# A change to a kernel

A Trainium2 kernel in raw Bass. Each change is traced through the code before it is run; then its result is given, and at the end why.

## The inputs

From the reference program:

~~~python
D_MODEL = 1024
BATCH = 1
SEQ = 128
DEPTH = 2
DEC_BATCH = 1
DEC_SEQ = 512
PAST_LEN = 128
GRID_W = 64
POS_BASE = 10000.0
EPS = 1e-6
A_HEADS = 4
A_DK = 128
A_DV = 128
A_DIM = A_HEADS * A_DV
SHORT_CONV = 7
CHUNK = 64
B_CH = D_MODEL // 2
B_CONV = 31
MIX_WIDTH = A_DIM + B_CH
P_AB = 4 * A_DIM + 4 * A_HEADS + 2 * B_CH
C_GROUPS = 8
PEER_HEADS = 8
PEER_KEYS = 128
PEER_N = PEER_KEYS * PEER_KEYS
PEER_DK = 128
PEER_TOPK = 16
PEER_BLOCK = 128
kernel_name = 'hybrid_deltanet_conformer_fnet_peer_diffusion_step'
F32 = jnp.float32
_drawn_inputs = setup_inputs
def setup_inputs(seed: int = 0) -> dict:
    key = jax.random.key(seed)
    ks = jax.random.split(key, 32)
    ne = (DEPTH + 1) // 2
    no = DEPTH // 2
    nrm = lambda i, shape, scale: jax.random.normal(ks[i], shape, F32) * scale
    dt = jnp.exp(jax.random.uniform(ks[12], (ne, 2, A_HEADS), F32, math.log(1e-3), math.log(0.1)))
    return {
        'x_prompt': nrm(0, (BATCH, SEQ, D_MODEL), 1.0),
        'x_sample': nrm(1, (DEC_BATCH, DEC_SEQ, D_MODEL), 1.0),
        'state_delta': nrm(2, (DEC_BATCH, ne, 2, A_HEADS, A_DK, A_DV), 0.1),
        'c': nrm(3, (DEC_BATCH, D_MODEL), 1.0),
        'c_ctx': nrm(4, (D_MODEL,), 1.0),
        'ada_w': nrm(5, (DEPTH, D_MODEL, 6 * D_MODEL), 0.5 * D_MODEL ** -0.5),
        'ada_b': nrm(6, (DEPTH, 6 * D_MODEL), 0.02),
        'norm1_g': 1.0 + nrm(7, (DEPTH, D_MODEL), 0.02),
        'norm2_g': 1.0 + nrm(8, (DEPTH, D_MODEL), 0.02),
        'w_in_ab': nrm(9, (ne, D_MODEL, P_AB), D_MODEL ** -0.5),
        'conv_qkv_w': nrm(10, (ne, SHORT_CONV, 3 * A_DIM), SHORT_CONV ** -0.5),
        'a_log': jnp.log(jax.random.uniform(ks[11], (ne, 2, A_HEADS), F32, 1.0, 16.0)),
        'dt_bias': dt + jnp.log(-jnp.expm1(-dt)),
        'delta_norm_g': 1.0 + nrm(13, (ne, A_DV), 0.02),
        'conf_dw_w': nrm(14, (ne, B_CONV, B_CH), B_CONV ** -0.5),
        'conf_dw_b': nrm(15, (ne, B_CH), 0.02),
        'conf_ln_g': 1.0 + nrm(16, (ne, B_CH), 0.02),
        'conf_ln_b': nrm(17, (ne, B_CH), 0.02),
        'w_out_ab': nrm(18, (ne, MIX_WIDTH, D_MODEL), MIX_WIDTH ** -0.5),
        'w_out_c': nrm(19, (no, D_MODEL, D_MODEL), D_MODEL ** -0.5),
        'peer_wq': nrm(20, (DEPTH, D_MODEL, PEER_HEADS * 2 * PEER_DK), D_MODEL ** -0.5),
        'peer_k1': nrm(21, (DEPTH, PEER_HEADS, PEER_KEYS, PEER_DK), PEER_DK ** -0.5),
        'peer_k2': nrm(22, (DEPTH, PEER_HEADS, PEER_KEYS, PEER_DK), PEER_DK ** -0.5),
        'peer_u': nrm(23, (DEPTH, PEER_N, D_MODEL), D_MODEL ** -0.5),
        'peer_v': nrm(24, (DEPTH, PEER_N, D_MODEL), 0.5),
        'final_norm_g': 1.0 + nrm(25, (D_MODEL,), 0.02),
    }
def setup_inputs(seed=0):
    import zlib
    import numpy as np
    out = dict(_drawn_inputs(seed))
    spreads = {}
    factors = {'state_delta': 5.589,
     'norm2_g': 19.276,
     'delta_norm_g': 75.809,
     'conf_dw_b': 5.543,
     'conf_ln_g': 74.504,
     'conf_ln_b': 75.687,
     'final_norm_g': 23.697}
    for name, (base, spread) in spreads.items():
        noise = np.random.default_rng([zlib.crc32(name.encode()), seed]).standard_normal(out[name].shape)
        drawn = base * np.exp(spread * noise) if base else spread * noise
        out[name] = jnp.asarray(drawn.astype(out[name].dtype))
    for name, factor in factors.items():
        out[name] = (out[name] * factor).astype(out[name].dtype)
    return out
~~~

## The kernel

This version passes the check below. Parts that the changes do not touch are left out, as marked.

~~~python
from contextlib import ExitStack
import numpy as np
import concourse.bass as bass
from concourse import mybir
F32 = mybir.dt.float32
F32R = mybir.dt.float32r
U32 = mybir.dt.uint32
ALU = mybir.AluOpType
ACT = mybir.ActivationFunctionType
AX = mybir.AxisListType
P = 128
D = 1024
NC = D // P
S_CTX, S_DEC = 128, 512
T = S_CTX + S_DEC
TILES = T // P
SEGS = ((0, S_CTX), (S_CTX, T))
HALF = T // 2
# ... lines 19 to 21 left out
HEADS = 4
# ... lines 23 to 27 left out
LEN_A = T + 3 * PAD_A
LEN_B = T + 3 * PAD_B
B_CH = D // 2
PEER_HEADS = 8
TOPK = 16
NSC = 2 * PEER_HEADS
# ... lines 34 to 37 left out
class Sems:
    def __init__(self, nc, stage):
        self.nc, self.stage, self.taken = nc, stage, []
    def __call__(self, name):
        self.taken.append(self.nc.alloc_semaphore(f"{self.stage}_{name}"))
# ... lines 43 to 46 left out
class Steps:
    def __init__(self, eng, sem):
        self.eng, self.sem, self.n = eng, sem, 0
    def done(self, ins):
        ins.then_inc(self.sem, 1)
        self.n += 1
        return self.n
    def wait(self, n=None):
        self.eng.wait_ge(self.sem, self.n if n is None else n)
    def link(self, ins):
        self.done(ins)
        self.wait()
class LoopSteps(Steps):
# ... lines 60 to 62 left out
    def wait(self, n=None):
        self.eng.wait_ge(self.sem, self.t * self.per + (self.n if n is None else n))
# ... lines 65 to 69 left out
def load_stage(nc, m, d):
    sm = Sems(nc, "load")
    loaded, added = sm("loaded"), sm("added")
    with nc.sbuf_tensor("pos", [P, NC, S_DEC], F32) as pos:
# ... lines 74 to 88 left out
SLAB = 512
SLABS = 6 * D // SLAB
WINDOW = 2 * (2 * SLABS - 1)
class Modulation:
    def __init__(self, nc, sm, es, m, d, l, first, count):
        self.nc, self.m, self.d, self.l, self.first, self.count = nc, m, d, l, first, count
        self.full, self.used = ([sm(f"slab_{x}{j}") for j in range(2)] for x in ("full", "used"))
        self.rows_ready, self.turned, self.steps = sm("rows_ready"), sm("mod_turned"), sm("mod_steps")
        self.slab = es.enter_context(nc.sbuf_tensor(f"slab{l}{first}", [P, 2, NC, SLAB], F32))
        self.rows = es.enter_context(nc.sbuf_tensor(f"modrows{l}{first}", [P, SLAB], F32))
# ... lines 99 to 123 left out
    def finish(self, dve):
        m, l, b = self.m, self.l, SLAB // P
        st = Steps(dve, self.steps)
        dve.wait_ge(self.turned, 1)
        cols = slice(b * self.first, b * (self.first + self.count))
        st.link(self.nc.vector.tensor_tensor(
            m["mod"][:, l].rearrange("p a c k -> p (a c) k")[:, cols].rearrange("p (n b) k -> p b n k", b=b),
            self.mod_ps[:].rearrange("p b (n k) -> p b n k", k=2),
            m["adab"][:, l, cols].rearrange("p (n b) -> p b n", b=b).unsqueeze(3).to_broadcast([P, b, self.count, 2]), ALU.add))
        parts = range(self.first * SLAB // D, (self.first + self.count) * SLAB // D)
        for n in range(2):
            if 1 + 3 * n in parts:
                st.link(self.nc.vector.scalar_tensor_tensor(
                    out=m["amul"][:, l, n], in0=m["mod"][:, l, 1 + 3 * n], scalar=1.0,
                    in1=m["gains"][:, 2 * l + n, :].unsqueeze(2).to_broadcast([P, NC, 2]), op0=ALU.add, op1=ALU.mult))
def ada_stage(nc, m, d):
    sm = Sems(nc, "ada")
# ... lines 141 to 169 left out
        for (a, b), ps in zip(SEGS, psums):
            mm = nc.tensor.matmul(ps[:, 0:b - a], ones[:], sq[:, c % 2, a:b], start=c == 0, stop=c == n - 1)
        mm.then_inc(sq_used, 1)
def norm_stage(nc, m, tag, mul, add, out):
    sm = Sems(nc, tag)
    sq_ready, sq_used, var_ready, std_ready, steps = (sm(x) for x in ("sq_ready", "sq_used", "var_ready", "std_ready", "steps"))
# ... lines 176 to 178 left out
    with nc.sbuf_tensor(tag + "sq", [P, 2, T], F32) as sq, nc.sbuf_tensor(tag + "var", [P, T], F32) as var, \
            nc.sbuf_tensor(tag + "rstd", [P, T], F32) as rstd, nc.sbuf_tensor(tag + "xn", [P, 2, T], F32) as xn, \
            nc.sbuf_tensor(tag + "h", [P, 2, T], F32) as h, \
            nc.psum_tensor(tag + "ssA", [P, 128], F32) as ssA, nc.psum_tensor(tag + "ssB", [P, 512], F32) as ssB:
# ... lines 183 to 242 left out
def block_products(nc, ps, j, whi, wlo, hi, lo, beside=()):
# ... lines 244 to 254 left out
def project_stage(nc, tag, w_dram, nb, hi, lo, on_act, evacuate, store=None, beside=None):
    sm = Sems(nc, tag)
    raw_full, hi_done, split, mm_done, evac_done = (
        [sm(f"{x}{j}") for j in range(2)] for x in ("raw_full", "hi_done", "split", "mm_done", "evac_done"))
    stored = [sm(f"stored{j}") for j in range(2)] if store is not None else None
    n_it = nb // 2
    other = beside(sm) if beside else None
    with nc.sbuf_tensor(tag + "raw", [P, 2, NC * P], F32) as raw, nc.sbuf_tensor(tag + "whi", [P, 2, NC * P], F32R) as whi, \
            nc.sbuf_tensor(tag + "wlo", [P, 2, NC * P], F32R) as wlo, \
            nc.psum_tensor(tag + "ps0", [P, 2, 512], F32) as ps0, nc.psum_tensor(tag + "ps1", [P, 2, 512], F32) as ps1:
        psums = (ps0, ps1)
        def take(eng, i, j):
            eng.wait_ge(mm_done[j], i + 2)
            if store is not None:
                eng.wait_ge(stored[j], (i + 1) * 16)
            eng.nop(nofuse=True)
            evacuate(i * 2 + j, j, psums[j]).then_inc(evac_done[j], 1)
            if store is not None:
                hold(eng, evac_done[j], i + 2)
                buf, dram = store
                eng.dma_start(dram[bass.ds(i * 2 + j, 1)].rearrange("o p n -> p (o n)"), buf[:, j]).then_inc(stored[j], 16)
        with nc.Block() as block:
            @block.sync
            def _(sp):
                credit(sp, split + mm_done + evac_done)
                if store is not None:
                    credit(sp, stored, 16)
                if other:
                    other.load(sp)
                with sp.Fori(0, n_it) as i:
                    for j in range(2):
                        hold(sp, split[j], i + 1)
                        sp.dma_start(raw[:, j], w_dram[bass.ds(i * 2 + j, 1)].rearrange("o p n -> p (o n)")).then_inc(raw_full[j], 16)
            @block.scalar
            def _(act):
                def split_hi(i, j):
                    act.wait_ge(raw_full[j], (i + 1) * 16)
                    act.wait_ge(mm_done[j], i + 1)
                    nc.scalar.copy(whi[:, j, :], raw[:, j, :]).then_inc(hi_done[j], 1)
                if on_act:
                    run_ahead(act, n_it, split_hi, lambda i, j: take(act, i, j))
                    for x in stored or ():
                        act.wait_ge(x, 16 * (n_it + 1))
                else:
                    with act.Fori(0, n_it) as i:
                        for j in range(2):
                            split_hi(i, j)
            @block.vector
            def _(dve):
                def split_lo(i, j):
                    dve.wait_ge(hi_done[j], i + 1)
                    nc.vector.tensor_tensor(wlo[:, j, :], raw[:, j, :], whi[:, j, :].bitcast(F32), ALU.subtract).then_inc(split[j], 1)
                if on_act:
                    if other:
                        other.start(dve)
                    with dve.Fori(0, n_it) as i:
                        for j in range(2):
                            split_lo(i, j)
                            if other:
                                other.step(dve, i, j)
                    if other:
                        other.finish(dve, n_it)
                else:
                    run_ahead(dve, n_it, split_lo, lambda i, j: take(dve, i, j))
            @block.tensor
            def _(pe):
                with pe.Fori(0, n_it) as i:
                    for j in range(2):
                        pe.wait_ge(split[j], i + 2)
                        pe.wait_ge(evac_done[j], i + 1)
                        block_products(nc, psums[j], j, whi, wlo, hi, lo).then_inc(mm_done[j], 1)
    sm.close()
def copy_out(nc, dst, first=0):
    def evacuate(n, j, ps):
        return nc.scalar.copy(halves(dst[:, bass.ds(n + first, 1), :].rearrange("p o t -> p (o t)")), ps[:, :, 0:HALF])
    return evacuate
def add_to_x(nc, m, gate):
    def evacuate(n, j, ps):
        for half, a, b, k in PIECES:
            x = m["xT"][:, bass.ds(n, 1), a:b].rearrange("p o t -> p (o t)")
            g = gate[:, bass.ds(n, 1), k:k + 1].rearrange("p o t -> p (o t)")
            last = nc.vector.scalar_tensor_tensor(out=x, in0=ps[:, half, a - half * HALF:b - half * HALF], scalar=g, in1=x,
                                                  op0=ALU.mult, op1=ALU.add)
        return last
# ... lines 339 to 367 stand in the diff
        qt = shelf[:, 0:NSC * P].rearrange("p (n t) -> p n t", t=P)
        sc = shelf[:, NSC * P:2 * NSC * P]
        hrow = shelf[:, 2 * NSC * P:2 * NSC * P + D]
# ... lines 371 to 523 stand in the diff
            for n in range(PAIRS):
                if n >= RING:
                    pool.wait_ge(dot_done, n - RING + 1)
                nc.gpsimd.indirect_dma_start(out=ring[:, n % RING, :], out_offset=None, in_=table,
                                             in_offset=bass.IndirectOffsetOnAxis(ap=eidx[:, n:n + 1], axis=0)).then_inc(row_full[n % RING], 16)
        @block.vector
        def _(dve):
            v = nc.vector
# ... lines 532 to 548 stand in the diff
                    st.done(v.max(out_v[:, h, 0:8], values))
                st.wait()
                for values, _, h in pairs:
                    st.done(v.max_index(out_i[:, h, 0:8], out_v[:, h, 0:8], values))
                for values, scratch, h in pairs:
                    st.done(v.match_replace(scratch, out_v[:, h, 0:8], values, NEG))
                st.wait()
                for _, scratch, h in pairs:
                    st.done(v.max(out_v[:, h, 8:16], scratch))
# ... lines 558 to 620 stand in the diff
                    dve.wait_ge(row_full[n % RING], 16 * (n // RING + 1))
                    v.tensor_tensor_reduce(ring[:, n % RING, :], ring[:, n % RING, :], hrow, 1.0, 0.0, ALU.mult, ALU.add,
                                           ew[:, n:n + 1]).then_inc(dot_done, 1)
            dve.wait_ge(gelu_done, 1)
            v.tensor_tensor(ew[:], ew[:], eg[:], ALU.mult).then_inc(weighed, 1)
            dve.wait_ge(weighed, 1)
    sm.close()
def experts_out_stage(nc, m, tag, v_dram, g_dram, a_dram, x_dram, gate, eidx, ew):
    sm = Sems(nc, tag)
    v_full, ga_full, row_full = ([sm(f"{x}{j}") for j in range(3)] for x in ("v_full", "ga_full", "row_full"))
    x_full, v_hi, v_lo, w_ready, w_hi, w_lo, mm_done, chunk_done, added, axpy, turned, joined = (
        sm(x) for x in ("x_full", "v_hi", "v_lo", "w_ready", "w_hi", "w_lo", "mm_done", "chunk_done", "added", "axpy", "turned",
                        "joined"))
    with ExitStack() as es:
        sb = lambda n, shape, dt=F32: es.enter_context(nc.sbuf_tensor(tag + n, shape, dt))
        raw = sb("raw", [P, 3, D])
        vhi, vlo = sb("vhi", [P, 3, D], F32R), sb("vlo", [P, 3, D], F32R)
        ga = sb("ga", [P, 3, 2, S_DEC])
        w = sb("w", [P, 3, S_DEC])
        whi, wlo = sb("whi", [P, 3, S_DEC], F32R), sb("wlo", [P, 3, S_DEC], F32R)
        ring, acc = sb("ring", [P, 3, D]), sb("acc", [P, 2, D])
        psums = [es.enter_context(nc.psum_tensor(f"{tag}ps{c}", [P, S_DEC], F32)) for c in range(NC)]
        ident = m["mats"][:, IDENT, :]
        block = es.enter_context(nc.Block())
        @block.sync
        def _(sp):
            for s in range(P):
                if s >= 3:
                    sp.wait_ge(v_lo, s - 2)
                sp.dma_start(raw[:, s % 3], v_dram[s * P:(s + 1) * P, :]).then_inc(v_full[s % 3], 16)
                if s >= 3:
                    sp.wait_ge(w_ready, s - 2)
                for k, src in enumerate((g_dram, a_dram)):
                    sp.dma_start(ga[:, s % 3, k], src[s]).then_inc(ga_full[s % 3], 16)
                if s == 4:
                    sp.dma_start(m["xT"][:], x_dram).then_inc(x_full, 16)
        @block.scalar
        def _(act):
            for s in range(P):
                act.wait_ge(v_full[s % 3], 16 * (s // 3 + 1))
                if s >= 3:
                    act.wait_ge(mm_done, s - 2)
                nc.scalar.copy(vhi[:, s % 3, :], raw[:, s % 3, :]).then_inc(v_hi, 1)
                act.wait_ge(w_ready, s + 1)
                nc.scalar.copy(whi[:, s % 3, :], w[:, s % 3, :]).then_inc(w_hi, 1)
        @block.gpsimd
        def _(pool):
            def gather(n):
                if n >= 3:
                    pool.wait_ge(axpy, n - 2)
                nc.gpsimd.indirect_dma_start(out=ring[:, n % 3, :], out_offset=None, in_=v_dram,
                                             in_offset=bass.IndirectOffsetOnAxis(ap=eidx[:, n:n + 1], axis=0)).then_inc(row_full[n % 3], 16)
            for s in range(P):
                pool.wait_ge(v_hi, s + 1)
                nc.gpsimd.tensor_tensor(vlo[:, s % 3, :], raw[:, s % 3, :], vhi[:, s % 3, :].bitcast(F32), ALU.subtract).then_inc(v_lo, 1)
                gather(s)
        @block.vector
        def _(dve):
            v = nc.vector
            def product(s):
                dve.wait_ge(ga_full[s % 3], 32 * (s // 3 + 1))
                if s >= 3:
# ... lines 683 to 685 left out
            for s in range(P):
# ... lines 687 to 689 left out
                v.tensor_tensor(wlo[:, s % 3, :], w[:, s % 3, :], whi[:, s % 3, :].bitcast(F32), ALU.subtract).then_inc(w_lo, 1)
                if s >= 1:
                    n = s - 1
                    dve.wait_ge(row_full[n % 3], 16 * (n // 3 + 1))
                    if n < 2:
                        v.tensor_scalar(acc[:, n, :], ring[:, n % 3, :], ew[:, n:n + 1], None, ALU.mult).then_inc(axpy, 1)
                    else:
                        dve.wait_ge(axpy, n - 1)
                        v.scalar_tensor_tensor(out=acc[:, n % 2, :], in0=ring[:, n % 3, :], scalar=ew[:, n:n + 1], in1=acc[:, n % 2, :],
                                               op0=ALU.mult, op1=ALU.add).then_inc(axpy, 1)
            n = PAIRS - 1
            dve.wait_ge(row_full[n % 3], 16 * (n // 3 + 1))
            dve.wait_ge(axpy, n - 1)
            v.scalar_tensor_tensor(out=acc[:, n % 2, :], in0=ring[:, n % 3, :], scalar=ew[:, n:n + 1], in1=acc[:, n % 2, :],
                                   op0=ALU.mult, op1=ALU.add).then_inc(axpy, 1)
            dve.wait_ge(axpy, PAIRS)
            v.tensor_tensor(acc[:, 0, :], acc[:, 0, :], acc[:, 1, :], ALU.add).then_inc(joined, 1)
# ... lines 707 to 737 left out
IDENT, IOTA, INCL, NMATS = 0, 1, 2, 4
STRICT, LEVEL = 0, 2
NMASKS = LEVEL + 2 * LEVELS
def constants():
    r, c = np.arange(P)[:, None], np.arange(P)[None, :]
    mats = [r == c, np.broadcast_to(c, (P, P)), r <= c, r >= c, r < c, r > c]
    for level in range(LEVELS):
        s = 1 << level
        pair = r // (2 * s) == c // (2 * s)
# ... lines 747 to 752 left out
def decay_stage(nc, m, d, hi, lo, lg, beta, gcol):
    sm = Sems(nc, "decay")
    full, wsplit, rows_made, rows_taken, made, steps, act_steps, summed = (
        sm(x) for x in ("full", "wsplit", "rows_made", "rows_taken", "made", "steps", "act_steps", "summed"))
    K = 4 * HEADS
    with nc.sbuf_tensor("wab", [P, NC, 16], F32) as wab, nc.sbuf_tensor("wabhi", [P, NC, 16], F32R) as wabhi, \
            nc.sbuf_tensor("wablo", [P, NC, 16], F32R) as wablo, nc.sbuf_tensor("alog", [P, 2, 8], F32) as alog, \
            nc.sbuf_tensor("alpha", [P, TILES, 8], F32) as alpha, nc.sbuf_tensor("abuf", [P, 3, TILES, 8], F32) as abuf, \
            nc.sbuf_tensor("abrows", [P, T], F32) as rows, nc.psum_tensor("abT", [P, 2, 512], F32) as abT, \
            nc.psum_tensor("abps", [P, TILES, 16], F32) as abps, nc.psum_tensor("gps", [P, TILES, 8], F32) as gps:
# ... lines 763 to 816 left out
class ShortConvolution:
    def __init__(self, nc, sm, d, src, dst, w):
        self.nc, self.d, self.src, self.dst, self.w = nc, d, src, dst, w
# ... lines 820 to 827 left out
    def step(self, dve, i, j):
        v, n = self.nc.vector, LEN_A - TAPS_A + 1
        half = (TAPS_A + 1) // 2
        for tap in range(j * half, min((j + 1) * half, TAPS_A)):
            if tap:
                hold(dve, self.conv, i * (2 * TAPS_A) + 2 * tap)
            for e in range(2):
                b = bass.ds(i * 2 + e, 1)
                flat = lambda ap: ap.rearrange("p o t -> p (o t)")
# ... lines 837 to 839 left out
                else:
                    ins = v.scalar_tensor_tensor(out=out, in0=x, scalar=wt, in1=out, op0=ALU.mult, op1=ALU.add)
                ins.then_inc(self.conv, 1)
    def finish(self, dve, n_it):
        dve.wait_ge(self.conv, n_it * 2 * TAPS_A)
EARLY_TAPS = 3
def qkv_norm_stage(nc, m, d, dst, zc, z, hh, acc, w):
    conf = zc[:, HEADS:, :]
    N_B = B_CH // P
    sm = Sems(nc, "conv")
# ... lines 850 to 852 left out
        sm(x) for x in ("sq_ready", "sq_used", "var_ready", "std_ready", "inv_ready", "normed", "silued"))
    with nc.sbuf_tensor("csq", [P, 2, N], F32) as sq, \
            nc.sbuf_tensor("cvar", [P, 2, T], F32) as var, nc.sbuf_tensor("cstd", [P, 2, T], F32) as std, \
            nc.psum_tensor("cA", [P, 512], F32) as cA, nc.psum_tensor("cB", [P, 512], F32) as cB, \
            nc.psum_tensor("cC", [P, 512], F32) as cC, nc.psum_tensor("cD", [P, 512], F32) as cD, \
            ExitStack() as es:
        psums = ((cA, cB), (cC, cD))
# ... lines 860 to 924 left out
class ConformerConvolution:
# ... lines 926 to 928 left out
    def gate(self, dve, conf):
# ... lines 930 to 938 left out
    def taps(self, dve, taps):
        v, nb, n = self.nc.vector, B_CH // P, LEN_B - TAPS_B + 1
        for tap in taps:
            for b in range(nb):
# ... lines 943 to 947 left out
                else:
                    ins = v.scalar_tensor_tensor(out=out, in0=x, scalar=wt, in1=out, op0=ALU.mult, op1=ALU.add)
                ins.then_inc(self.sem, 1)
                self.n += 1
def conformer_stage(nc, m, d, out, hh, acc, w, hi, lo, first):
    sm = Sems(nc, "conf")
    NB = B_CH // P
    N = LEN_B - TAPS_B + 1
    taps_done, sq_ready, sq_used, steps, act_steps, sum_done, centred, var_done, scaled, split = (
        sm(x) for x in ("taps_done", "sq_ready", "sq_used", "steps", "act_steps", "sum_done", "centred",
                        "var_done", "scaled", "split"))
    with nc.sbuf_tensor("bsq", [P, 2, N], F32) as sq, \
            nc.sbuf_tensor("bmean", [P, N], F32) as mean, nc.sbuf_tensor("brstd", [P, N], F32) as rstd, \
            nc.psum_tensor("bA", [P, 512], F32) as bA, nc.psum_tensor("bB", [P, 512], F32) as bB, \
# ... lines 962 to 1039 left out
def tokens_stage(nc, m, qkv, tok):
    sm = Sems(nc, "tok")
    made, taken = ([sm(f"{x}{j}") for j in range(2)] for x in ("made", "taken"))
    with nc.psum_tensor("tA", [P, HEADS, P], F32) as tA, nc.psum_tensor("tB", [P, HEADS, P], F32) as tB:
# ... lines 1044 to 1062 left out
def delta_stage(nc, m, d, qkv, tok, lg, beta, gcol, o_acc, state_out):
    sm = Sems(nc, "delta")
# ... lines 1065 to 1070 left out
    with ExitStack() as es:
        sb = lambda n, shape, dt=F32: es.enter_context(nc.sbuf_tensor("dl_" + n, shape, dt))
        lgb, betab = sb("lgb", [P, DH, P]), sb("betab", [P, DH, P])
        egbc, dt_, nm, pt = sb("egbc", [P, DH, P]), sb("dt", [P, DH, P]), sb("nm", [P, DH, P]), sb("pt", [P, DH, P])
        X, Z, Qt = sb("X", [P, DH, P]), sb("Z", [P, DH, P]), sb("Qt", [P, DH, P])
# ... lines 1076 to 1078 left out
        gl, kd, eg, egl, beg = (sb(n, [P, DH]) for n in ("gl", "kd", "eg", "egl", "beg"))
# ... lines 1080 to 1082 left out
        ident = m["mats"][:, IDENT, :]
# ... lines 1084 to 1275 left out
def gated_norm_stage(nc, m, o_acc, z, hi, lo):
    sm = Sems(nc, "onorm")
    sq_ready, made, var_ready, std_ready, steps, out_ready, hi_ready, root_used = (
        sm(x) for x in ("sq_ready", "made", "var_ready", "std_ready", "steps", "out_ready", "hi_ready", "root_used"))
    with nc.sbuf_tensor("osq", [P, HEADS, T], F32) as sq, nc.sbuf_tensor("ovar", [P, HEADS, T], F32) as var, \
            nc.psum_tensor("oA", [P, 512], F32) as oA, nc.psum_tensor("oB", [P, 512], F32) as oB:
# ... lines 1282 to 1320 left out
    sm = Sems(nc, "dft")
    full, dhi, dlo, one_mm, one_hi, one_lo, two_mm, two_hi, two_lo, two_out = (
        sm(x) for x in ("full", "dhi", "dlo", "one_mm", "one_hi", "one_lo", "two_mm", "two_hi", "two_lo", "two_out"))
# ... lines 1324 to 1326 left out
        sb = lambda n, shape, dt=F32: es.enter_context(nc.sbuf_tensor("ft_" + n, shape, dt))
# ... lines 1328 to 1407 left out
        sb = lambda es, n, shape, dt=F32: es.enter_context(nc.sbuf_tensor(n, shape, dt))
# ... lines 1409 to 1418 left out
        g_dram = nc.dram_tensor("g_scratch", [P, P, S_DEC], F32, kind="Internal").ap()
        a_dram = nc.dram_tensor("a_scratch", [P, P, S_DEC], F32, kind="Internal").ap()
# ... lines 1421 to 1448 left out
        sb = lambda e, n, shape, dt=F32: e.enter_context(nc.sbuf_tensor(n, shape, dt))
# ... lines 1450 to 1483 left out
    with nc.sbuf_tensor(tag + "eidx", [P, P], U32) as eidx, nc.sbuf_tensor(tag + "ew", [P, P], F32) as ew, \
            nc.sbuf_tensor(tag + "eg", [P, P], F32) as eg:
# ... lines 1486 to 1521 left out
    keys = np.stack([g(peer_k1), g(peer_k2)], 2)
# ... lines 1523 to 1562 left out
~~~

## The check

Each version is built for the chip and then run in the instruction-level simulator with its race detector on. The run must end, and the outputs must be finite and agree with the reference within bounds. A version can fail by a data race, a semaphore race, a deadlock, NaN or inf, wrong values, a read of memory that it has not written, or a refusal by the build. The simulator fills memory that was never written with NaN and refuses most reads of bytes that still belong to an earlier tile. The race detector takes semaphore waits and drains, with what follows from them, as order. Queue order serves between TensorE's matmuls and transposes, except in the row-tile case below; on another engine it does not order a compute instruction's write after an earlier compute instruction's read, whatever the distance. It also counts as data races, when nothing orders them, two engines on one PSUM bank and 32-partition quadrant, reads included; two matmuls from different row tiles of one tiling mode into one bank and quadrant; and two Pool instructions in which different Q7 cores both read or both write the same 16 partitions, the cores being counted from each operand's start partition. A wait on an engine's compute instruction covers its earlier compute instructions. Most reads of SBUF or PSUM bytes last written under another tensor's name are refused, padding included.

## Change 1, to the kernel above

~~~diff
--- before.py
+++ after.py
@@ -339,29 +339,52 @@
     return evacuate
 QUAD = 4
 NQ = P // QUAD
+DEC_TILES = S_DEC // P
+NQUADS = NQ * DEC_TILES
+HALF_QUADS = NQ // 2
+HALF_TOK = P // 2
 STORES = 4
-DEC_TILES = S_DEC // P
-PRE = 16
-PER = (P - PRE) // DEC_TILES
-ROUTE = [1] + [PRE + PER * k for k in range(DEC_TILES)]
-FIRST_QUADS = 13
-QUADS = 3
+WIN = 23
+W0 = 30
+SCORES = [1, 15] + [W0 + WIN * k for k in range(DEC_TILES - 1)]
+WINDOWS = [W0 + WIN * k for k in range(DEC_TILES)]
 PAIRS = P
 RING = 3
+def quad_plan():
+    plan = [[] for _ in range(P)]
+    for k, w in enumerate(WINDOWS):
+        for q in range(NQ):
+            plan[w + q * WIN // NQ].append(k * NQ + q)
+    return plan
+def route_plan(n_tasks):
+    plan = [[] for _ in range(P)]
+    for k, s in enumerate(SCORES):
+        span = 12 if k < 2 else WIN - 4
+        for i in range(n_tasks):
+            plan[s + 2 + i * span // n_tasks].append((k, i))
+    return plan
+def dot_plan():
+    plan, n = [[] for _ in range(P)], 0
+    for b in range(W0, P):
+        for _ in range(2 if b >= P - (PAIRS - (P - W0)) else 1):
+            plan[b].append(n)
+            n += 1
+    assert n == PAIRS, n
+    return plan
 def experts_in_stage(nc, m, tag, d, l, hi, lo, q_dram, a_dram, g_dram, x_dram, eidx, ew, eg):
     sm = Sems(nc, tag)
-    raw_full, stored, row_full = ([sm(f"{x}{j}") for j in range(n)] for x, n in (("raw_full", 3), ("stored", 2), ("row_full", RING)))
+    raw_full, stored, row_full = ([sm(f"{x}{j}") for j in range(n)] for x, n in (("raw_full", 2), ("stored", 2), ("row_full", RING)))
     hi_done, lo_done, mm_done, act_done = (sm(x) for x in ("hi_done", "lo_done", "mm_done", "act_done"))
     spilled, keys_full, q_full, scored, s_taken, exp_ready, exp_done, ready, turned, t_taken, g_stored = (
         sm(x) for x in ("spilled", "keys_full", "q_full", "scored", "s_taken", "exp_ready", "exp_done", "ready", "turned",
                         "t_taken", "g_stored"))
-    one1, one2, made, taken, steps, cand_used = (sm(x) for x in ("one1", "one2", "made", "taken", "steps", "cand_used"))
+    one1, far, one2, made, taken, steps, cand_used = (sm(x) for x in ("one1", "far", "one2", "made", "taken", "steps", "cand_used"))
     h_turned, h_taken, listed, dot_done, gelu_done, weighed = (
         sm(x) for x in ("h_turned", "h_taken", "listed", "dot_done", "gelu_done", "weighed"))
     table = d[f"urows{l}"]
     with ExitStack() as es:
         sb = lambda n, shape, dt=F32: es.enter_context(nc.sbuf_tensor(tag + n, shape, dt))
-        raw = sb("raw", [P, 3, D])
+        raw = sb("raw", [P, 2, D])
         whi, wlo = sb("whi", [P, 3, D], F32R), sb("wlo", [P, 3, D], F32R)
         a_out = sb("a_out", [P, 2, S_DEC])
         shelf = m["xT"][:].rearrange("p c t -> p (c t)")
@@ -371,153 +394,192 @@
         eq = sc.rearrange("p (n a) -> p n a", a=TOPK)
         cand = sb("cand", [P, PEER_HEADS, TOPK * TOPK])
         keys = cand[:].rearrange("p h (n k) -> p (h n) k", k=P)
+        idx = cand[:, 0, :].bitcast(U32).rearrange("p (n a) -> p n a", a=TOPK)
         rest = sb("rest", [P, 2, 2 * P])
-        val, idx, idxf = sb("val", [P, NSC, TOPK]), sb("idx", [P, NSC, TOPK], U32), sb("idxf", [P, NSC, TOPK])
-        sv, si = sb("sv", [P, PEER_HEADS, TOPK]), sb("si", [P, PEER_HEADS, TOPK], U32)
-        pick = sb("pick", [P, 2, P], U32)
+        val, idxf = sb("val", [P, NSC, TOPK]), sb("idxf", [P, NSC, TOPK])
+        pick = val[:].rearrange("p n a -> p (n a)").bitcast(U32).rearrange("p (w n) -> p w n", w=2)
         pickf = rest[:, 0, :].rearrange("p (w n) -> p w n", w=2)
         rows = sb("rows", [P, 2, P])
+        si = rows[:, 0, :].bitcast(U32).rearrange("p (h k) -> p h k", h=PEER_HEADS)
+        sv = rows[:, 1, :].rearrange("p (h k) -> p h k", h=PEER_HEADS)
         ex, gate = sb("ex", [P, PEER_HEADS, TOPK]), sb("gate", [P, PEER_HEADS, TOPK])
         den, rden = sb("den", [P, PEER_HEADS]), sb("rden", [P, PEER_HEADS])
-        tops = sb("tops", [P, 3, P])
-        oh1, oh2 = sb("oh1", [P, 2, QUAD, P]), sb("oh2", [P, 2, QUAD, P])
-        g = sb("g", [P, P, P])
+        tops = sb("tops", [P, 2, 4, P])
+        oh1, oh2 = sb("oh1", [P, 3, QUAD, P]), sb("oh2", [P, 3, QUAD, P])
+        g = [sb(f"g{j}", [P, P, HALF_TOK]) for j in range(2)]
         ring = sb("ring", [P, RING, D])
-        psums = [es.enter_context(nc.psum_tensor(f"{tag}ps{j}", [P, S_DEC], F32)) for j in range(4)]
+        psums = [es.enter_context(nc.psum_tensor(f"{tag}ps{j}", [P, S_DEC], F32)) for j in range(2)]
+        pairs_ps = [es.enter_context(nc.psum_tensor(f"{tag}pair{k}", [P, QUAD, P], F32)) for k in range(2)]
         bank = [es.enter_context(nc.psum_tensor(f"{tag}bank{k}", [P, QUAD, P], F32)) for k in range(4)]
         ident, iota = m["mats"][:, IDENT, :], m["mats"][:, IOTA, :]
         block = es.enter_context(nc.Block())
-        def place(b):
-            k = 0 if b < PRE else 1 + (b - PRE) // PER
-            return k, b - ROUTE[k]
-        def quads(r):
-            return range(QUADS * (r - FIRST_QUADS), min(QUADS * (r - FIRST_QUADS + 1), NQ)) if r >= FIRST_QUADS else range(0)
-        dots = [[] for _ in range(P + 3)]
-        n = 0
-        for b in range(PRE, P):
-            for _ in range(2 if place(b)[1] in (0, 12, 24, 26) else 1):
-                dots[b].append(n)
-                n += 1
-        assert n == PAIRS, n
+        quads, routes, dots = quad_plan(), route_plan(21), dot_plan()
         @block.sync
         def _(sp):
             sp.dma_start(x_dram, m["xT"][:]).then_inc(spilled, 16)
             def load(b):
-                if b >= 3:
-                    sp.wait_ge(lo_done, b - 2)
-                sp.dma_start(raw[:, b % 3], d["u"][l][b]).then_inc(raw_full[b % 3], 16)
-            def load_scores(k):
+                if b >= 2:
+                    sp.wait_ge(lo_done, b - 1)
+                sp.dma_start(raw[:, b % 2], d["u"][l][b]).then_inc(raw_full[b % 2], 16)
+            def load_keys(k):
                 if k:
                     sp.wait_ge(cand_used, k)
                 sp.dma_start(keys, d["keys"][l]).then_inc(keys_full, 16)
+            def load_q(k):
                 if k:
                     sp.wait_ge(scored, k)
                 else:
                     sp.wait_ge(spilled, 16)
                 sp.dma_start(qt, q_dram[:, :, k * P:(k + 1) * P].rearrange("h p t -> p h t")).then_inc(q_full, 16)
             load(0)
-            load_scores(0)
             load(1)
+            load_keys(0)
+            load_q(0)
             for b in range(2, P):
                 load(b)
-                k, r = place(b)
-                if r == 12 and k < DEC_TILES:
-                    load_scores(k + 1)
+                for k in range(1, DEC_TILES + 1):
+                    if b == SCORES[k - 1] + 6:
+                        load_q(k)
+                    if b == SCORES[k] - (0 if k < 3 else 3):
+                        load_keys(k)
         @block.tensor
         def _(pe):
             for c in range(NC):
                 for x in (hi, lo):
                     mm = nc.tensor.matmul(bank[c // 4][:, c % 4, :], x[:, c, 0:S_CTX].bitcast(F32), ident, start=x is hi, stop=x is lo)
             mm.then_inc(h_turned, 1)
-            def quad(k, q):
-                n = (k - 1) * NQ + q
+            def quad(n):
                 pe.wait_ge(one1, n + 1)
                 pe.wait_ge(one2, n + 1)
                 if n >= 2:
                     pe.wait_ge(taken, n - 1)
                 for e in range(QUAD):
-                    mm = nc.tensor.matmul(bank[q % 2][:, e, :], oh1[:, q % 2, e, :], oh2[:, q % 2, e, :], start=True, stop=True)
+                    mm = nc.tensor.matmul(pairs_ps[n % 2][:, e, :], oh1[:, n % 3, e, :], oh2[:, n % 3, e, :], start=True, stop=True)
                 mm.then_inc(made, 1)
             for b in range(P):
-                k, r = place(b)
-                todo = list(quads(r)) if k else []
+                todo = list(quads[b])
                 pe.wait_ge(lo_done, b + 1)
-                if b >= 4:
-                    pe.wait_ge(act_done, b - 3)
+                if b >= 2:
+                    pe.wait_ge(act_done, b - 1)
                 for c in range(NC):
-                    if todo and c in (1, 4, 7):
-                        quad(k, todo.pop(0))
+                    if todo and c in (2, 6):
+                        quad(todo.pop(0))
                     for n, (x, y) in enumerate(((whi, hi), (whi, lo), (wlo, hi))):
-                        mm = nc.tensor.matmul(psums[b % 4][:], x[:, b % 3, c * P:(c + 1) * P], y[:, c, S_CTX:T],
+                        mm = nc.tensor.matmul(psums[b % 2][:], x[:, b % 3, c * P:(c + 1) * P], y[:, c, S_CTX:T],
                                               start=c == 0 and n == 0, stop=c == NC - 1 and n == 2)
                 mm.then_inc(mm_done, 1)
-                if r == 0:
-                    pe.wait_ge(keys_full, 16 * (k + 1))
-                    pe.wait_ge(q_full, 16 * (k + 1))
-                    pe.wait_ge(h_taken, 2)
-                    if k > 1:
-                        pe.wait_ge(taken, (k - 1) * NQ)
-                        pe.wait_ge(t_taken, k - 1)
-                    if k:
-                        pe.wait_ge(s_taken, 4 * k)
-                    for h in range(NSC):
-                        mm = nc.tensor.matmul(bank[h // 4][:, h % 4, :], qt[:, h, :], keys[:, h, :], start=True, stop=True)
-                    mm.then_inc(scored, 1)
-                if r == 12 and k:
-                    pe.wait_ge(ready, k + 1)
-                    for w, src in enumerate((rows[:, 0, :], rows[:, 1, :], gate[:].rearrange("p h k -> p (h k)"))):
-                        mm = nc.tensor.transpose(bank[2][:, w, :], src, ident)
-                    mm.then_inc(turned, 1)
+                for k in range(DEC_TILES + 1):
+                    if b == SCORES[k]:
+                        pe.wait_ge(keys_full, 16 * (k + 1))
+                        pe.wait_ge(q_full, 16 * (k + 1))
+                        pe.wait_ge(h_taken, 2)
+                        if k > 1:
+                            pe.wait_ge(t_taken, 2 * (k - 1))
+                        if k:
+                            pe.wait_ge(s_taken, 4 * k)
+                        for h in range(NSC):
+                            mm = nc.tensor.matmul(bank[h // 4][:, h % 4, :], qt[:, h, :], keys[:, h, :], start=True, stop=True)
+                        mm.then_inc(scored, 1)
+                    if k and b == WINDOWS[k - 1] - 2:
+                        pe.wait_ge(ready, k + 1)
+                        for w, src in enumerate((rows[:, 0, :], rows[:, 1, :], gate[:].rearrange("p h k -> p (h k)"))):
+                            mm = nc.tensor.transpose(bank[2][:, w, :], src, ident)
+                        mm.then_inc(turned, 1)
         @block.scalar
         def _(act):
             def split_hi(b):
-                act.wait_ge(raw_full[b % 3], 16 * (b // 3 + 1))
+                act.wait_ge(raw_full[b % 2], 16 * (b // 2 + 1))
                 if b >= 3:
                     act.wait_ge(mm_done, b - 2)
-                nc.scalar.copy(whi[:, b % 3, :], raw[:, b % 3, :]).then_inc(hi_done, 1)
+                nc.scalar.copy(whi[:, b % 3, :], raw[:, b % 2, :]).then_inc(hi_done, 1)
+            def distances(n):
+                if n < NQUADS:
+                    k, t0 = n // NQ, n % NQ * QUAD
+                    if n % NQ == 0:
+                        act.wait_ge(t_taken, 2 * (k + 1))
+                    if n >= 3:
+                        act.wait_ge(made, n - 2)
+                    for e in range(QUAD):
+                        last = nc.scalar.activation(oh2[:, n % 3, e, :], iota, ACT.Abs, bias=tops[:, k % 2, 0, t0 + e:t0 + e + 1], scale=-1.0)
+                    last.then_inc(far, 1)
+            def gated_one_hots(n):
+                if n < NQUADS:
+                    k, t0 = n // NQ, n % NQ * QUAD
+                    act.wait_ge(far, n + 1)
+                    for e in range(QUAD):
+                        last = nc.scalar.activation(oh2[:, n % 3, e, :], oh2[:, n % 3, e, :], ACT.Relu,
+                                                    bias=tops[:, k % 2, 2, t0 + e:t0 + e + 1], scale=tops[:, k % 2, 3, t0 + e:t0 + e + 1])
+                    last.then_inc(one2, 1)
+            def take(n):
+                h, t0 = n // HALF_QUADS, n % HALF_QUADS * QUAD
+                if n % HALF_QUADS == 0 and h >= 2:
+                    act.wait_ge(g_stored, 16 * STORES * (h - 1))
+                act.wait_ge(made, n + 1)
+                nc.scalar.copy(g[h % 2][:, :, t0:t0 + QUAD].rearrange("p i t -> p t i"), pairs_ps[n % 2][:]).then_inc(taken, 1)
+            def store_half(h, s):
+                i0, t0 = s * (P // STORES), h * HALF_TOK
+                act.wait_ge(taken, (h + 1) * HALF_QUADS)
+                act.dma_start(g_dram[i0:i0 + P // STORES, :, t0:t0 + HALF_TOK].rearrange("i p t -> p i t"),
+                              g[h % 2][:, i0:i0 + P // STORES]).then_inc(g_stored, 16)
+            def finish(b):
+                act.wait_ge(mm_done, b + 1)
+                if b >= 2:
+                    act.wait_ge(stored[b % 2], 16 * (b // 2))
+                nc.scalar.activation(a_out[:, b % 2, :], psums[b % 2][:], ACT.Gelu_apprx_tanh).then_inc(act_done, 1)
+            def store(b):
+                act.wait_ge(act_done, b + 1)
+                act.dma_start(a_dram[b], a_out[:, b % 2]).then_inc(stored[b % 2], 16)
             split_hi(0)
+            split_hi(1)
             act.wait_ge(h_turned, 1)
             act.wait_ge(spilled, 16)
             for j in range(2):
                 nc.scalar.copy(hrow[:, j * 512:(j + 1) * 512], bank[j][:].rearrange("p a b -> p (a b)")).then_inc(h_taken, 1)
-            split_hi(1)
-            for b in range(P):
-                k, r = place(b)
+            halves_due = []
+            for b in range(P + 1):
+                if b:
+                    finish(b - 1)
                 if b + 2 < P:
                     split_hi(b + 2)
-                if r == FIRST_QUADS and k > 1:
-                    act.wait_ge(g_stored, (k - 1) * (16 * STORES))
-                for q in quads(r) if k else ():
-                    act.wait_ge(made, (k - 1) * NQ + q + 1)
-                    nc.scalar.copy(g[:, :, q * QUAD:(q + 1) * QUAD].rearrange("p i t -> p t i"), bank[q % 2][:]).then_inc(taken, 1)
-                act.wait_ge(mm_done, b + 1)
-                if b >= 2:
-                    act.wait_ge(stored[b % 2], 16 * (b // 2))
-                nc.scalar.activation(a_out[:, b % 2, :], psums[b % 4][:], ACT.Gelu_apprx_tanh).then_inc(act_done, 1)
-                act.wait_ge(act_done, b + 1)
-                act.dma_start(a_dram[b], a_out[:, b % 2]).then_inc(stored[b % 2], 16)
-                if r == 0:
-                    act.wait_ge(scored, k + 1)
-                    if k:
-                        act.wait_ge(ready, k)
-                    for j in range(4):
-                        nc.scalar.copy(sc[:, j * 512:(j + 1) * 512], bank[j][:].rearrange("p a b -> p (a b)")).then_inc(s_taken, 1)
-                if r == 9:
+                if b:
+                    store(b - 1)
+                if b == P:
+                    break
+                for k in range(DEC_TILES + 1):
+                    if b == SCORES[k] + 1:
+                        act.wait_ge(scored, k + 1)
+                        if k:
+                            act.wait_ge(ready, k)
+                        for j in range(4):
+                            nc.scalar.copy(sc[:, j * 512:(j + 1) * 512], bank[j][:].rearrange("p a b -> p (a b)")).then_inc(s_taken, 1)
+                if any(i == 14 for _, i in routes[b]):
+                    k = routes[b][0][0]
                     act.wait_ge(exp_ready, k + 1)
                     nc.scalar.activation(ex[:], ex[:], ACT.Exp).then_inc(exp_done, 1)
-                if r == 12 and k:
-                    act.wait_ge(turned, k)
-                    nc.scalar.copy(tops[:], bank[2][:, 0:3, :]).then_inc(t_taken, 1)
-                if k and r >= PER - STORES:
-                    act.wait_ge(taken, k * NQ)
-                    i0 = (r - PER + STORES) * (P // STORES)
-                    i1 = i0 + P // STORES
-                    act.dma_start(g_dram[i0:i1, :, (k - 1) * P:k * P].rearrange("i p t -> p i t"), g[:, i0:i1]).then_inc(g_stored, 16)
+                for k in range(DEC_TILES):
+                    if b == WINDOWS[k] - 1:
+                        act.wait_ge(turned, k + 1)
+                        nc.scalar.copy(tops[:, k % 2, 0:3, :], bank[2][:, 0:3, :]).then_inc(t_taken, 1)
+                        nc.scalar.mul(tops[:, k % 2, 3, :], bank[2][:, 2, :], -1.0).then_inc(t_taken, 1)
+                        if k == 0:
+                            distances(0)
+                            distances(1)
+                            gated_one_hots(0)
+                for h, s in halves_due[:1]:
+                    store_half(h, s)
+                del halves_due[:1]
+                for n in quads[b]:
+                    distances(n + 2)
+                    gated_one_hots(n + 1)
+                    take(n)
+                    if n % HALF_QUADS == HALF_QUADS - 1:
+                        halves_due += [(n // HALF_QUADS, s) for s in range(STORES)]
+            assert not halves_due
             act.wait_ge(dot_done, PAIRS)
             nc.scalar.activation(ew[:], ew[:], ACT.Gelu_apprx_tanh).then_inc(gelu_done, 1)
             for j in range(2):
                 act.wait_ge(stored[j], 16 * (P // 2))
-            act.wait_ge(g_stored, 16 * STORES * DEC_TILES)
+            act.wait_ge(g_stored, 16 * STORES * 2 * DEC_TILES)
         @block.gpsimd
         def _(pool):
             pool.wait_ge(listed, 1)
@@ -532,17 +594,16 @@
             st = Steps(dve, steps)
             def split_lo(b):
                 dve.wait_ge(hi_done, b + 1)
-                v.tensor_tensor(wlo[:, b % 3, :], raw[:, b % 3, :], whi[:, b % 3, :].bitcast(F32), ALU.subtract).then_inc(lo_done, 1)
-            def one_hots(k, q):
-                j, n, t0 = q % 2, (k - 1) * NQ + q, q * QUAD
-                if n >= 2:
-                    dve.wait_ge(made, n - 1)
-                v.tensor_tensor(oh1[:, j], iota.unsqueeze(1).to_broadcast([P, QUAD, P]),
-                                tops[:, 1, t0:t0 + QUAD].unsqueeze(2).to_broadcast([P, QUAD, P]), ALU.is_equal).then_inc(one1, 1)
-                for e in range(QUAD):
-                    last = v.tensor_scalar(oh2[:, j, e, :], iota, tops[:, 0, t0 + e:t0 + e + 1], tops[:, 2, t0 + e:t0 + e + 1],
-                                           ALU.is_equal, ALU.mult)
-                last.then_inc(one2, 1)
+                v.tensor_tensor(wlo[:, b % 3, :], raw[:, b % 2, :], whi[:, b % 3, :].bitcast(F32), ALU.subtract).then_inc(lo_done, 1)
+            def plain_one_hots(n):
+                if n < NQUADS:
+                    k, t0 = n // NQ, n % NQ * QUAD
+                    if n % NQ == 0:
+                        dve.wait_ge(t_taken, 2 * (k + 1))
+                    if n >= 3:
+                        dve.wait_ge(made, n - 2)
+                    v.tensor_tensor(oh1[:, n % 3], iota.unsqueeze(1).to_broadcast([P, QUAD, P]),
+                                    tops[:, k % 2, 1, t0:t0 + QUAD].unsqueeze(2).to_broadcast([P, QUAD, P]), ALU.is_equal).then_inc(one1, 1)
             def top16(source, h0, out_v, out_i):
                 pairs = [(source(h0 + e), rest[:, e, 0:source(h0 + e).shape[-1]], h0 + e) for e in range(2)]
                 for values, _, h in pairs:
@@ -558,63 +619,72 @@
                 st.wait()
                 for _, scratch, h in pairs:
                     st.done(v.max_index(out_i[:, h, 8:16], out_v[:, h, 8:16], scratch))
-            def choose(k, w):
-                st.link(v.tensor_tensor(eq, pickf[:, w, :].unsqueeze(2).to_broadcast([P, P, TOPK]),
-                                        iota[:, 0:TOPK].unsqueeze(1).to_broadcast([P, P, TOPK]), ALU.is_equal))
+            def candidates(k):
+                st.wait()
+                st.link(v.tensor_copy(idxf[:], idx))
+                v1 = val[:, 0:NSC:2, :].unsqueeze(3).to_broadcast([P, PEER_HEADS, TOPK, TOPK])
+                v2 = val[:, 1:NSC:2, :].unsqueeze(2).to_broadcast([P, PEER_HEADS, TOPK, TOPK])
+                st.link(v.tensor_tensor(cand[:].rearrange("p h (a b) -> p h a b", a=TOPK), v1, v2, ALU.add))
+            def picks(k):
+                st.wait()
+                v.tensor_tensor(ex[:], sv, sv[:, :, 0:1].to_broadcast([P, PEER_HEADS, TOPK]), ALU.subtract).then_inc(exp_ready, 1)
+                flat = rows[:, 0, :].bitcast(U32)
+                st.done(v.tensor_single_scalar(pick[:, 0, :], flat, 4, op=ALU.logical_shift_right))
+                st.link(v.tensor_single_scalar(pick[:, 1, :], flat, TOPK - 1, op=ALU.bitwise_and))
+                st.link(v.tensor_copy(pickf, pick))
+                dve.sem_inc(cand_used, 1)
+            def choose(k, w, part):
                 eq4 = eq.rearrange("p (h k) a -> p h k a", h=PEER_HEADS)
-                st.link(v.tensor_tensor(eq4, eq4, idxf[:, w:NSC:2, :].unsqueeze(2).to_broadcast([P, PEER_HEADS, TOPK, TOPK]), ALU.mult))
-                if w == 0 and k > 1:
-                    dve.wait_ge(turned, k - 1)
-                st.link(v.tensor_reduce(rows[:, w, :], eq, AX.X, ALU.add))
-            def route(k, r):
-                if r == 1:
+                if part == 0:
+                    st.link(v.tensor_tensor(eq, pickf[:, w, :].unsqueeze(2).to_broadcast([P, P, TOPK]),
+                                            iota[:, 0:TOPK].unsqueeze(1).to_broadcast([P, P, TOPK]), ALU.is_equal))
+                if part == 1:
+                    st.link(v.tensor_tensor(eq4, eq4, idxf[:, w:NSC:2, :].unsqueeze(2).to_broadcast([P, PEER_HEADS, TOPK, TOPK]), ALU.mult))
+                if part == 2:
+                    if w == 0:
+                        dve.wait_ge(exp_ready, k + 1)
+                    st.link(v.tensor_reduce(rows[:, w, :], eq, AX.X, ALU.add))
+            def gates(k):
+                dve.wait_ge(exp_done, k + 1)
+                st.link(v.tensor_reduce(den[:], ex[:], AX.X, ALU.add))
+                st.link(v.reciprocal(rden[:], den[:]))
+                out = gate[:] if k else eg[:].rearrange("p (h k) -> p h k", h=PEER_HEADS)
+                v.tensor_tensor(out, ex[:], rden[:].unsqueeze(2).to_broadcast([P, PEER_HEADS, TOPK]), ALU.mult).then_inc(ready, 1)
+                if k == 0:
+                    v.scalar_tensor_tensor(out=eidx[:], in0=rows[:, 0, :], scalar=float(P), in1=rows[:, 1, :],
+                                           op0=ALU.mult, op1=ALU.add).then_inc(listed, 1)
+            def route(k, i):
+                if i == 0:
                     dve.wait_ge(s_taken, 4 * (k + 1))
-                if 1 <= r <= 4:
-                    for h in range(4 * (r - 1), 4 * r, 2):
-                        top16(lambda h: sc[:, h * P:(h + 1) * P], h, val, idx)
-                if r == 5:
-                    st.wait()
-                    st.done(v.tensor_copy(idxf[:], idx[:]))
-                    v1 = val[:, 0:NSC:2, :].unsqueeze(3).to_broadcast([P, PEER_HEADS, TOPK, TOPK])
-                    v2 = val[:, 1:NSC:2, :].unsqueeze(2).to_broadcast([P, PEER_HEADS, TOPK, TOPK])
-                    dve.wait_ge(scored, k + 1)
-                    st.link(v.tensor_tensor(cand[:].rearrange("p h (a b) -> p h a b", a=TOPK), v1, v2, ALU.add))
-                if 5 <= r <= 8:
-                    top16(lambda h: cand[:, h, :], 2 * (r - 5), sv, si)
-                if r == 9:
-                    st.wait()
-                    v.tensor_tensor(ex[:], sv[:], sv[:, :, 0:1].to_broadcast([P, PEER_HEADS, TOPK]), ALU.subtract).then_inc(exp_ready, 1)
-                    flat = si[:].rearrange("p h k -> p (h k)")
-                    st.done(v.tensor_single_scalar(pick[:, 0, :], flat, 4, op=ALU.logical_shift_right))
-                    st.link(v.tensor_single_scalar(pick[:, 1, :], flat, TOPK - 1, op=ALU.bitwise_and))
-                    st.done(v.tensor_copy(pickf, pick[:]))
-                    st.wait()
-                    dve.sem_inc(cand_used, 1)
-                if r in (10, 11):
-                    choose(k, r - 10)
-                if r == 11:
-                    dve.wait_ge(exp_done, k + 1)
-                    st.link(v.tensor_reduce(den[:], ex[:], AX.X, ALU.add))
-                    st.link(v.reciprocal(rden[:], den[:]))
-                    out = gate[:] if k else eg[:].rearrange("p (h k) -> p h k", h=PEER_HEADS)
-                    v.tensor_tensor(out, ex[:], rden[:].unsqueeze(2).to_broadcast([P, PEER_HEADS, TOPK]), ALU.mult).then_inc(ready, 1)
-                    if k == 0:
-                        v.scalar_tensor_tensor(out=eidx[:], in0=rows[:, 0, :], scalar=float(P), in1=rows[:, 1, :],
-                                               op0=ALU.mult, op1=ALU.add).then_inc(listed, 1)
+                    if k > 1:
+                        dve.wait_ge(turned, k - 1)
+                if i < 8:
+                    top16(lambda h: sc[:, h * P:(h + 1) * P], 2 * i, val, idx)
+                elif i == 8:
+                    candidates(k)
+                    if k == 1:
+                        dve.wait_ge(listed, 1)
+                elif i < 13:
+                    top16(lambda h: cand[:, h, :], 2 * (i - 9), sv, si)
+                elif i == 13:
+                    picks(k)
+                elif i < 20:
+                    choose(k, (i - 14) // 3, (i - 14) % 3)
+                else:
+                    gates(k)
             split_lo(0)
+            split_lo(1)
             for b in range(P):
-                k, r = place(b)
-                if r == FIRST_QUADS and k:
-                    dve.wait_ge(t_taken, k)
-                if k:
-                    for q in quads(r)[:1]:
-                        one_hots(k, q)
-                if b + 1 < P:
-                    split_lo(b + 1)
-                if k:
-                    for q in quads(r)[1:]:
-                        one_hots(k, q)
-                route(k, r)
+                if b + 2 < P:
+                    split_lo(b + 2)
+                for k in range(DEC_TILES):
+                    if b == WINDOWS[k] - 1 and k == 0:
+                        plain_one_hots(0)
+                        plain_one_hots(1)
+                for n in quads[b]:
+                    plain_one_hots(n + 2)
+                for k, i in routes[b]:
+                    route(k, i)
                 for n in dots[b]:
                     if n == 0:
                         dve.wait_ge(h_taken, 2)
~~~

### Trace

1. The diff, hunk by hunk.
 - Constants: `WIN = 23`, `W0 = 30`, so `SCORES` = [1, 15, 30, 53, 76] and `WINDOWS` = [30, 53, 76, 99]. `quad_plan`, `route_plan` and `dot_plan` replace `place`/`quads`.
 - Semaphores and buffers: `raw_full` and `raw` go from 3 to 2 slots, and `far` is new. `idx` becomes a view of `cand`, `pick` a view of `val`, `si`/`sv` views of `rows`. `tops` is [P,2,4,P], `oh1`/`oh2` have 3 slots, `g` becomes two halves, PSUM is `psums` x2, `pairs_ps` x2, `bank` x4.
 - SP: `load_scores` is split into `load_keys` and `load_q`.
 - PE: `quad(n)` uses `pairs_ps[n % 2]`; scores and transposes move to new blocks.
 - ACT: `distances`, `gated_one_hots`, `take`, `store_half`, `finish` and `store` are new or moved.
 - DVE: `plain_one_hots`, and routing in 21 tasks.

2. Space and banks. PSUM is 2+2+4 = 8 tensors of 2 KiB, all 8 banks. SBUF per partition: `raw` -4 KiB; `oh1`+`oh2` +4 KiB; `tops` 1.5 to 4 KiB, +2.5; `idx`, `sv`+`si` and `pick` -3 together; `g` 2 x 32 KiB = 64 as before. The net is -0.5 KiB, so there is no growth.

3. Three-slot weights over two-slot `raw`. `load(2)` waits `lo_done` 1, so raw slot 0 has been read by `split_lo(0)`, which itself followed `hi_done` 1. `split_hi(3)` waits `mm_done` 1 before whi slot 0 is rewritten. `wlo` is rewritten after `hi_done`, which carries the same wait. PE block 2 waits `act_done` 1, so psums slot 0 is free. These close.

4. Does `idx` inside `cand` collide with `keys`? `route(k, 0)` waits `s_taken` 4(k+1). ACT's copies wait `scored` k+1, so the key matmuls have finished. `candidates` links the copy of `idx` to `idxf` before it overwrites `cand`. `load_keys(k)` waits `cand_used` k, incremented after `picks`. All bytes stay under the name `cand`. Closed.

5. Do `si`/`sv` inside `rows` overwrite something live? Routing 1 waits `listed` 1 at i == 8, before task 9 writes `sv`; that covers the `eidx` read. Routing k > 1 waits `turned` k-1. `choose` part 2 waits `exp_ready` before it writes `rows`, and `flat` was read by linked instructions. `pick` overwrites `val` after `candidates` linked its read. Reuse of `ex`: the next `s_taken` follows ACT's wait on `ready`. Closed.

6. Bank reuse. Scores(2) at block 30 waits `t_taken` 2, so `bank[2]` has been read. Transposes wait `ready` k+1, which implies `s_taken` 4(k+1). h copies are covered by `h_taken` 2. No two-engine overlap is seen here.

7. First routings by block. Routing 0 runs at 3 to 14. Routing 1 runs at 17 to 28, with `picks` at 24, the Exp at 25 and `gates` at 28. The first transposes follow PE block 28 and wait `ready` 2, given in DVE iteration 28. That iteration needs only `hi_done` 31 from ACT iteration 28, which needs `mm_done` 28. No cycle. ACT at b = 29 takes the tops, giving `t_taken` = 2.

8. First quads. ACT at 29 then runs `distances(0)`, `distances(1)` and `gated_one_hots(0)`: `t_taken` >= 2 holds. At b = 30, `quads[30]` holds q with q*23//32 == 0: q = 0 and 1. ACT emits `distances(2)`, `gated_one_hots(1)`, `take(0)`. PE's quad 0 needs `one1` 1 and `one2` 1, both given at 29. Then `distances(3)` waits `made` 1, which is met. `oh2[:, n % 3]` is rewritten only after `made` n-2, and the in-place Relu waits `far`. A middle trip works.

9. What about the end of a window, where `distances(n + 2)` reaches into the next one? In window 0, q = 29 falls at 30 + 667//32 = 50, q = 30 at 30 + 690//32 = 51, q = 31 at 30 + 713//32 = 52. So `quads[51]` = [30], and ACT iteration 51 calls `distances(32)`.
 In `distances(32)`: k = 32 // 32 = 1, `n % NQ == 0`, so `act.wait_ge(t_taken, 2 * (k + 1))` waits for 4.

10. Who raises `t_taken` from 2 to 4? The only increments are the two in ACT's own stream under `if b == WINDOWS[k] - 1`: for k = 1 that is b = 52. ACT is in iteration 51, so the increments stand later in the same instruction stream. The Trainium skill says each engine has its own instruction stream and ScalarE's queue is strict FIFO, so ACT cannot reach them. `t_taken` stays at 2.

11. Could a guard skip the call? `if n < NQUADS` passes, since 32 < 128. The `k == 0` preamble concerns only the first window. Nothing else increments `t_taken`. DVE stalls as well: in iteration 51 `plain_one_hots(32)` waits `t_taken` 4. PE finishes the blocks it has weights and `act_done` for, then stops. On DVE alone this wait would be harmless, because `split_lo(53)` was emitted before it; on ACT it is a wait on itself.

12. Remaining places, briefly. `store_half` for half 0 starts after q = 15 and waits `taken` 16, which has been issued by then. `dot_plan` gives 98 blocks plus 30 doubles = 128. `load_keys(3)` at SP block 50 waits `cand_used` 3, from `picks(2)` at DVE block 43. None of these fails earlier than ACT iteration 51.

13. Weighing. The aliases and the smaller rings are closed by named waits, and no race was found in blocks 0 to 50. The wait in ACT iteration 51 is unsatisfiable on every schedule, as the same engine must issue the increments one iteration later. The expected first failure is a hang.

Verdict before the run: it deadlocks (chance of passing: 3 in 100).

### Result

The version deadlocked.

~~~text
DeadlockException: Deadlock detected!
simulate(): machine quiescent with 5 timeline(s) still parked — deadlock:
  Core 0: ACT waits for an instruction of its own.
  The program has branches, so an instruction said to be still to come may never run.
  Core 0: ACT is stuck at I-10754 (EventSemaphore, just before kernel.py:503): p0u_t_taken (Sem120) is 2 and must be >= 4. ACT I-10775 (TensorCopy, kernel.py:562) would add 1, but comes 15 instructions after this wait, on the same engine; 5 more instructions would add to it.
  Core 0: PE is stuck at I-7233 (EventSemaphore, just before kernel.py:457): p0u_one2 (Sem124) is 31 and must be >= 32. ACT I-10763 (Activation, kernel.py:510) would add 1, but comes 8 instructions after I-10754, where ACT is stuck; 96 more instructions would add to it.
  Core 0: PL is stuck at I-12714 (RegisterMove, just before kernel.py:589): p0u_dot_done (Sem132) is 21 and must be >= 22. DVE I-39158 (ISA, kernel.py:692) would add 1, but comes 3 instructions after I-13914, where DVE is stuck; 106 more instructions would add to it.
  Core 0: DVE is stuck at I-13914 (EventSemaphore, just before kernel.py:605): p0u_t_taken (Sem120) is 2 and must be >= 4. ACT I-10775 (TensorCopy, kernel.py:562) would add 1, but comes 15 instructions after I-10754, where ACT is stuck; 5 more instructions would add to it.
  Core 0: SP is stuck at I-5425 (DMACopy, kernel.py:423): p0u_lo_done (Sem108) is 54 and must be >= 55. DVE I-13919 (TensorTensor, kernel.py:597) would add 1, but comes 4 instructions after I-13914, where DVE is stuck; 73 more instructions would add to it.
~~~

## Trying a fix

Steps 9 to 11: ACT's t_taken wait for 4 at kernel.py:503 precedes its increments at `b == WINDOWS[k] - 1`. Taking tops at `WINDOWS[k] - 2`, before the quads loop, cures every window. Also, `store_half(1, 0)` is issued ahead of `take(32)`'s g_stored wait for 64; half-by-half ordering is needed.

~~~diff
--- before.py
+++ after.py
@@ -520,4 +520,6 @@
                 i0, t0 = s * (P // STORES), h * HALF_TOK
                 act.wait_ge(taken, (h + 1) * HALF_QUADS)
+                if h and s == 0:
+                    act.wait_ge(g_stored, 16 * STORES * h)
                 act.dma_start(g_dram[i0:i0 + P // STORES, :, t0:t0 + HALF_TOK].rearrange("i p t -> p i t"),
                               g[h % 2][:, i0:i0 + P // STORES]).then_inc(g_stored, 16)
@@ -558,5 +560,5 @@
                     nc.scalar.activation(ex[:], ex[:], ACT.Exp).then_inc(exp_done, 1)
                 for k in range(DEC_TILES):
-                    if b == WINDOWS[k] - 1:
+                    if b == WINDOWS[k] - 2:
                         act.wait_ge(turned, k + 1)
                         nc.scalar.copy(tops[:, k % 2, 0:3, :], bank[2][:, 0:3, :]).then_inc(t_taken, 1)
~~~

At 28, 51, 74 and 97 the tops copy needs only PE's transposes of that block. DVE finishes the needed routing by 28, 50, 73 and 96, and quad 30 needs only one-hots and a `take` issued earlier, so no cycle returns. The g_stored wait orders each half's stores after the previous half's, and all of those were issued earlier. No space is added. A hidden race among the aliased buffers or a value fault is the remaining risk. Chance of passing: 83 in 100.

The patched version passed the check.

The run confirms that the deadlock is gone and that no other failure follows, though not on a chip, where the patched version was not run. The earlier `tops` copy cures it. The `g_stored` hunk was not tested alone. The try's "half-by-half ordering is needed" is too strong: before `store_half(1, 0)` and `take(32)`, `finish(52)` has already waited for `store(50)`, a later DMA of the same queue and engines than half 0's stores, so those have landed. The chosen wait gives up no overlap between one half's stores and the next half's here.

## Why change 1 failed

The deciding rule comes from the code and the Trainium skill's overview page: each engine has one instruction stream, so an increment behind a wait cannot satisfy it. A chip would hang too. Before the change no one-hots were built for a coming window: ACT copied `tops` at r == 12 and DVE first waited for it at `FIRST_QUADS`, 13.

The store count has its own rule, from the skill's DMA page: the engines of one DMA finish independently, so a later DMA's early increments can fill a wait meant for earlier ones while both are in flight. Before, the next window's stores were issued only after the wait for the earlier ones, so the count was exact.

The trace in hindsight. Steps 9 and 10 decided it: the lookahead of two crosses the window in iteration 51, and the increments stand in 52.
Step 11 is false in "PE finishes the blocks it has weights and `act_done` for, then stops": block 52 has `lo_done` 53 and `act_done` 51, yet PE parks inside it, in quad 31, on `one2`.
The slip does not change the outcome.
Step 12 checks `store_half` against `taken` alone and passes over the `g_stored` count in iteration 53.
The first result settles that simulation reached ACT iteration 51 and reports no race before that; the patched version then ran to the end.

To carry over. When a software pipeline with a lookahead is laid over windows, compute the iteration in which the lookahead first needs the next window's data, and check that any increments for that data which the waiting engine itself gives stand before the wait in its stream; the same iteration is early enough only if they precede the wait there.
